# A change to a kernel

A Trainium2 kernel in Tile. Each change is traced through the code before it is run; then its result is given, and at the end why.

## The inputs

From the reference program:

~~~python
D_MODEL = 1024
BATCH = 1
SEQ = 1024
DEPTH = 1
GRID_W = 64
CTX_LEN = 256
N_HEADS = 8
N_KV_HEADS = 2
HEAD_DIM = 64
GQA_GROUP = N_HEADS // N_KV_HEADS
ATT_WIDTH = N_HEADS * HEAD_DIM
KV_WIDTH = N_KV_HEADS * HEAD_DIM
CONV_WIDTH = D_MODEL - ATT_WIDTH
CONV_GROUPS = 8
CONV_K = 3
WINDOW = 128
BLOCK = 128
ROPE_THETA = 10000.0
N_EXPERTS = 16
EC_CAPACITY_FACTOR = 2
D_EXPERT = 1024
EPS = 1e-6
IN_WIDTH = ATT_WIDTH + 2 * KV_WIDTH + 3 * CONV_WIDTH
SPLIT_POINTS = [ATT_WIDTH, ATT_WIDTH + KV_WIDTH, ATT_WIDTH + 2 * KV_WIDTH,
                ATT_WIDTH + 2 * KV_WIDTH + CONV_WIDTH, ATT_WIDTH + 2 * KV_WIDTH + 2 * CONV_WIDTH]
kernel_name = "hybrid_dit_swa_shortconv_ecmoe"
_drawn_inputs = setup_inputs
def setup_inputs(seed: int = 0) -> dict:
    key = jax.random.key(seed)
    ks = jax.random.split(key, 17)
    D = D_MODEL
    nrm = jax.random.normal
    f32 = jnp.float32
    return {
        "x": nrm(ks[0], (BATCH, SEQ, D), f32),
        "c": nrm(ks[1], (BATCH, D), f32),
        "ctx": nrm(ks[2], (BATCH, CTX_LEN, D), f32),
        "c_ctx": nrm(ks[3], (D,), f32),
        "w_ada": nrm(ks[4], (DEPTH, D, 6 * D), f32) * (0.5 * D ** -0.5),
        "b_ada": nrm(ks[5], (DEPTH, 6 * D), f32) * 0.01,
        "g_mix": 1.0 + 0.1 * nrm(ks[6], (DEPTH, D), f32),
        "w_in": nrm(ks[7], (DEPTH, D, IN_WIDTH), f32) * D ** -0.5,
        "conv_w": nrm(ks[8], (DEPTH, CONV_K, CONV_WIDTH), f32) * CONV_K ** -0.5,
        "sink": nrm(ks[9], (DEPTH, N_HEADS), f32),
        "w_out": nrm(ks[10], (DEPTH, D, D), f32) * D ** -0.5,
        "g_ffn": 1.0 + 0.1 * nrm(ks[11], (DEPTH, D), f32),
        "w_router": nrm(ks[12], (DEPTH, D, N_EXPERTS), f32) * D ** -0.5,
        "w_gate": nrm(ks[13], (DEPTH, N_EXPERTS, D, D_EXPERT), f32) * D ** -0.5,
        "w_up": nrm(ks[14], (DEPTH, N_EXPERTS, D, D_EXPERT), f32) * D ** -0.5,
        "w_down": nrm(ks[15], (DEPTH, N_EXPERTS, D_EXPERT, D), f32) * D_EXPERT ** -0.5,
        "g_final": 1.0 + 0.1 * nrm(ks[16], (D,), f32),
    }
def setup_inputs(seed=0):
    import zlib
    import numpy as np
    out = dict(_drawn_inputs(seed))
    spreads = {}
    factors = {'ctx': 3.72, 'b_ada': 4.745, 'sink': 8.0, 'g_ffn': 3.268}
    for name, (base, spread) in spreads.items():
        noise = np.random.default_rng([zlib.crc32(name.encode()), seed]).standard_normal(out[name].shape)
        drawn = base * np.exp(spread * noise) if base else spread * noise
        out[name] = __import__('jax').numpy.asarray(drawn.astype(out[name].dtype))
    for name, factor in factors.items():
        out[name] = (out[name] * factor).astype(out[name].dtype)
    return out
~~~

## The kernel

This version passes the check below. Parts that the changes do not touch are left out, as marked.

~~~python
import math
import numpy as np
import concourse.bass as bass
import concourse.tile as tile
from concourse import mybir
from concourse._compat import with_exitstack
F32 = mybir.dt.float32
F32R = mybir.dt.float32r
BF = mybir.dt.bfloat16
I32 = mybir.dt.int32
AF = mybir.ActivationFunctionType
OP = mybir.AluOpType
AX = mybir.AxisListType
ET = mybir.EngineType
D = 1024
# ... lines 16 to 19 left out
NE = 16
CAP = 128
EPS = 1e-6
NT = S // 128
KC = D // 128
# ... lines 25 to 29 left out
NADD = 6
class Slots:
# ... lines 32 to 36 left out
    def get(self, shape, dtype, name, slot=None):
        assert slot is not None or self.free_list, sorted(self.names.values())
        i = self.free_list.pop(0) if slot is None else slot
        self.count += 1
        self.names[i] = name
        t = self.pool.tile([128, 2048], dtype, tag=f"slot{i}", name=f"{name}_{self.count}")
        return shaped(t, shape), i
    def put(self, *slots):
        for s in slots:
            assert s not in self.free_list
            self.free_list.append(s)
            self.names.pop(s, None)
def shaped(t, shape):
    v = t[:, :math.prod(shape)]
    if len(shape) == 2:
        v = v.rearrange("p (a b) -> p a b", a=shape[0])
    elif len(shape) == 3:
        v = v.rearrange("p (a b c) -> p a b c", a=shape[0], b=shape[1])
    return v
def weave(streams):
    left = [[g, 0.0, total] for g, total in streams]
    while left:
        s = min(left, key=lambda q: q[1] / q[2])
        try:
            s[1] += next(s[0])
        except StopIteration:
            left.remove(s)
def steps(*gens):
    for g in gens:
        yield from g
@with_exitstack
def tile_layer(ctx, tc, x, c, cx, c_ctx, w_ada, b_ada, g_mix, w_in, conv_w, sink, w_out, g_ffn,
               w_router, w_gate, w_up, w_down, g_final, rope, amask, ident_in, triu_in, iota_in, out):
    nc = tc.nc
    consts = ctx.enter_context(tc.tile_pool(name="consts", bufs=1))
    big = ctx.enter_context(tc.tile_pool(name="big", bufs=1))
    work = ctx.enter_context(tc.tile_pool(name="work", bufs=1))
    psum = ctx.enter_context(tc.tile_pool(name="psum", bufs=1, space=bass.MemoryType.PSUM))
    dram = ctx.enter_context(tc.tile_pool(name="dram", bufs=1, space=bass.MemoryType.DRAM))
    ctx.enter_context(tc.manual_schedule(engines={ET.PE}))
    slots = Slots(big, NSLOT)
    x_t = x.rearrange("o (t p) d -> (o t) p d", p=128)
    cx_t = cx.rearrange("o (t p) d -> (o t) p d", p=128)
    out_t = out.rearrange("o (t p) d -> (o t) p d", p=128)
    wada_k = w_ada.rearrange("o (k p) f -> (o k) p f", p=128)
    win_v = w_in.rearrange("o (k p) f -> p (o k) f", p=128)
    wout_v = w_out.rearrange("o (k p) f -> p (o k) f", p=128)
# ... lines 84 to 90 stand in the diff
        return w4(name, shape, dtype, "wm")
    def p2(i, name):
        return psum.tile([128, 2, 512], F32, tag=f"P{i}", name=name)
    def p1(i, name):
        return psum.tile([128, 512], F32, tag=f"C{i}", name=name)
    flip = [0]
    def p1n(name, n=2):
        flip[0] = (flip[0] + 1) % n
        return p1(flip[0], name)
    mm = nc.tensor.matmul
    def load_pair(src, i, name):
        t, s = slots.get((2, D), F32, name)
        nc.sync.dma_start(t, src.rearrange("o (t p) d -> p (o t) d", p=128)[:, 2 * i:2 * i + 2, :])
        return t, s
    wa = []
    def wa_load(k):
        t, s = slots.get((2 * D,), F32, "wa")
        nc.sync.dma_start(t, wada_k[k][:, 0:2 * D])
        wa.append((t, s))
    wa_load(0)
    ident = consts.tile([128, 128], F32, name="ident")
    nc.sync.dma_start(ident, ident_in)
    small = consts.tile([128, 128], F32, name="small")
    nc.sync.dma_start(small[0:8], c.rearrange("o (k p) -> (o k) p", p=128))
    nc.sync.dma_start(small[8:16], c_ctx.rearrange("(k p) -> k p", p=128))
    nc.sync.dma_start(small[16:64], b_ada.rearrange("o (k p) -> (o k) p", p=128))
# ... lines 117 to 127 stand in the diff
    wkv_r, s_wkvr = slots.get((8, 256), F32, "wkvr")
    nc.sync.dma_start(wkv_r, win_v[:, :, QW:768])
    xp = [load_pair(x, i, "xt") for i in range(2)]
    ropet = work.tile([128, NT, 3, 32], F32, tag="early", name="ropet")
    nc.sync.dma_start(ropet, rope)
    ssq = consts.tile([128, 16], F32, name="ssq")
    rstd = consts.tile([128, 16], F32, name="rstd")
    mhalf = consts.tile([128, 1], F32, name="mhalf")
    nc.vector.memset(mhalf, -0.5)
    ntmp = consts.tile([128, 2, 16], F32, name="ntmp")
    ones_b = consts.tile([128, 128], BF, name="ones_b")
    nc.vector.memset(ones_b, 1.0)
    ones_f = consts.tile([128, 1], F32, name="ones_f")
    nc.vector.memset(ones_f, 1.0)
    smallT = consts.tile([128, 92], F32, name="smallT")
    ps = p1n("ps_small")
    nc.tensor.transpose(ps[:, :92], small[:92], ident[:92, :92])
    nc.vector.tensor_copy(smallT, ps[:, :92])
    badaT = smallT[:, 32:64]
    gmixT = smallT[:, 64:72]
    convT_w = smallT[:, 72:84]
    gffnT = smallT[:, 84:92]
    silu_c = consts.tile([128, 16], F32, name="silu_c")
    nc.scalar.activation(silu_c, smallT[:, 0:16], AF.Silu)
    cst = consts.tile([128, 8, 4], F32R, name="cst")
    for j in range(2):
        sl = silu_c[:, 8 * j:8 * j + 8]
# ... lines 155 to 159 left out
    def rsqrt(col):
        a, y = ntmp[:, 0, col:col + 1], rstd[:, col:col + 1]
        nc.gpsimd.tensor_scalar(a, ssq[:, col:col + 1], 1.0 / D, EPS, op0=OP.mult, op1=OP.add)
        nc.gpsimd.tensor_tensor(y, a, mhalf, op=OP.pow)
    def squares(tiles, c0):
        n = len(tiles)
        for i, t in enumerate(tiles):
            nc.scalar.activation(w4("junk"), t, AF.Square, accum_out=ssq[:, c0 + i:c0 + i + 1])
        a = ntmp[:, 0, c0:c0 + n]
        nc.gpsimd.tensor_scalar(a, ssq[:, c0:c0 + n], 1.0 / D, EPS, op0=OP.mult, op1=OP.add)
        nc.gpsimd.tensor_tensor(rstd[:, c0:c0 + n], a, mhalf.to_broadcast([128, n]), op=OP.pow)
    def normed(tiles, c0):
        for i, t in enumerate(tiles):
            nc.vector.tensor_scalar(t, t, rstd[:, c0 + i:c0 + i + 1], None, op0=OP.mult)
# ... lines 174 to 178 left out
    def split(name, src, shape):
        hi, s1 = slots.get(shape, F32R, name + "h")
        lo, s2 = slots.get(shape, F32R, name + "l")
        nc.scalar.copy(hi, src)
        nc.vector.tensor_tensor(lo, src, hi.bitcast(F32), op=OP.subtract)
        return hi, lo, s1, s2
    pm = [p2(0, "pm0"), p2(1, "pm1")]
    for k in range(KC):
        t, s = wa[k]
        hi, s1 = slots.get((2 * D,), F32R, "wah")
        lo, s2 = slots.get((2 * D,), F32R, "wal")
        parts = 1 if k < KC - 1 else 2
        for i in range(parts):
            cols = slice(i * 2 * D // parts, (i + 1) * 2 * D // parts)
            nc.scalar.copy(hi[:, cols], t[:, cols])
            nc.vector.tensor_tensor(lo[:, cols], t[:, cols], hi[:, cols].bitcast(F32), op=OP.subtract)
            for w, first, last in ((hi, k == 0, False), (lo, False, k == KC - 1)):
                for n in range(4 * i // parts, 4 * (i + 1) // parts):
                    mm(pm[n // 2][:4, n % 2, :], cst[:, k, :], w[:, n * 512:(n + 1) * 512], start=first, stop=last)
        slots.put(s, s1, s2)
    mrow = slots.get((4, 512), F32, "mrow")
    for n in range(4):
        (nc.scalar.copy if n % 2 else nc.vector.tensor_copy)(mrow[0][:4, n], pm[n // 2][:4, n % 2, :])
# ... lines 202 to 204 left out
    for j in range(16):
        nc.tensor.transpose(pmT[:, 4 * j:4 * j + 4], mflat[:4, j * 128:(j + 1) * 128], ident[:4, :4])
    slots.put(mrow[1])
    mparts = work.tile([128, 16, 2, 2], F32, tag="sa", name="mparts")
    nc.vector.tensor_copy(mparts.rearrange("p j a b -> p (j a b)"), pmT[:, :64])
    pmTv = work.tile([128, 16, 2], F32, tag="lgT", name="pmTv")
    nc.vector.tensor_tensor(pmTv, mparts[:, :, :, 0], mparts[:, :, :, 1], op=OP.add)
    mshift = consts.tile([128, 8, 2], F32, name="mshift")
    mscale = consts.tile([128, 8, 2], F32, name="mscale")
    for j in (1, 0):
        nc.vector.tensor_tensor(mshift[:, :, j], pmTv[:, 0:8, j], smallT[:, 16:24], op=OP.add)
        nc.vector.tensor_tensor(mscale[:, :, j], pmTv[:, 8:16, j], smallT[:, 24:32], op=OP.add)
        nc.vector.scalar_tensor_tensor(mscale[:, :, j], mscale[:, :, j], 1.0, gmixT, op0=OP.add, op1=OP.mult)
    normed(tiles_of([ctx_tiles]), 8)
    wkv_h, skv1 = slots.get((8, 256), F32R, "wkvh")
    wkv_l, skv2 = slots.get((8, 256), F32R, "wkvl")
    for i in range(2):
        ks = slice(4 * i, 4 * i + 4)
        nc.scalar.copy(wkv_h[:, ks], wkv_r[:, ks])
        nc.vector.tensor_tensor(wkv_l[:, ks], wkv_r[:, ks], wkv_h[:, ks].bitcast(F32), op=OP.subtract)
    slots.put(s_wkvr)
    xp += [load_pair(x, 2 + i, "xt") for i in range(2)]
    sinkb = consts.tile([128, NH], F32, name="sinkb")
    sink8 = consts.tile([128, NH], F32, name="sink8")
    nc.sync.dma_start(sinkb, sink.partition_broadcast(128).rearrange("p o h -> p (o h)"))
    nc.vector.tensor_scalar(sink8, sinkb, -1.0, None, op0=OP.mult)
    def hT_slots(n, name):
        return [slots.get((4, n), F32R, name + a) for a in ("h", "l", "h", "l")]
    def build_hT(tiles, j, hT, k, mem=None):
        n = 128 * len(tiles)
        ps = p1n("ps_xt", 3)
        for i, t in enumerate(tiles):
            nc.tensor.transpose(ps[:, i * 128:(i + 1) * 128], t[:, k * 128:(k + 1) * 128], ident)
# ... lines 238 to 247 stand in the diff
        return hT[2 * g][0][:, kk, tok], hT[2 * g + 1][0][:, kk, tok]
    kcv, s_kc = slots.get((1536,), F32R, "kcv")
    KCx = kcv[:, 0:1024].rearrange("p (a b c) -> p a b c", a=2, b=2)
    VCx = kcv[:, 1024:1536].rearrange("p (a b) -> p a b", a=2)
    vx, s_vx = slots.get((8, 256), F32R, "vx")
    KX, s_kx = zip(*[slots.get((2, S), F32R, "kx") for _ in range(2)])
    def proj_kv(hT, banks, k):
        for i in range(2 * len(banks)):
            hi, lo = hl(hT, k, slice(i * 128, (i + 1) * 128))
            ps = banks[i // 2][:, (i % 2) * 256:(i % 2) * 256 + 256]
            mm(ps, hi, wkv_h[:, k], start=k == 0 and i % 2 == 0, stop=False, skip_group_check=True)
            mm(ps, hi, wkv_l[:, k], start=False, stop=False, skip_group_check=True)
            mm(ps, lo, wkv_h[:, k], start=False, stop=k == KC - 1 and i % 2 == 1, skip_group_check=True)
    def rotary(v, t0, nt, n):
        t12 = w4("t12", (2, nt * n * HD))
        out1, t2 = t12[:, 0], t12[:, 1]
        for i in range(nt):
            m = slice(i * n * HD, (i + 1) * n * HD)
            tab = ropet[:, t0 + i:t0 + i + 1]
            nc.vector.tensor_tensor(out1[:, m].rearrange("p (h d) -> p h d", d=32), v[i].rearrange("p (h d) -> p h d", d=32),
                                    tab[:, :, 0].to_broadcast([128, 2 * n, 32]), op=OP.mult)
            nc.vector.tensor_tensor(t2[:, m].rearrange("p (h d) -> p h d", d=HD), v[i].rearrange("p (h d) -> p h d", d=HD),
                                    tab[:, 0, 1:3].rearrange("p a b -> p (a b)").unsqueeze(1).to_broadcast([128, n, HD]),
                                    op=OP.mult)
        o, t = [q.rearrange("p (h d) -> p h d", d=HD) for q in (out1, t2)]
        nc.vector.tensor_tensor(o[:, :, 0:32], o[:, :, 0:32], t[:, :, 32:64], op=OP.add)
        nc.vector.tensor_tensor(o[:, :, 32:64], o[:, :, 32:64], t[:, :, 0:32], op=OP.add)
        return out1
    def kv_post(bank, vdst, t0, kp):
        v2 = bank.rearrange("p (t c) -> p t c", t=2)
        for i in range(2):
            vin = v2[:, i, 128:256].rearrange("p (a c) -> p a c", a=2)
            vd = vdst[:, i].rearrange("p (a b c) -> p a b c", a=2, b=2)
            nc.scalar.copy(vd[:, :, 0], vin)
            nc.vector.tensor_tensor(vd[:, :, 1], vin, vd[:, :, 0].bitcast(F32), op=OP.subtract)
        if t0 is None:
# ... lines 284 to 288 left out
        hi, lo = [kp[:, a].rearrange("p a (b c) -> p a b c", b=2) for a in range(2)]
        nc.scalar.copy(hi, kin)
        nc.vector.tensor_tensor(lo, kin, hi.bitcast(F32), op=OP.subtract)
        return kp
    def kv_late(half):
        both, s_ = slots.get((2, D), F32R, "kp")
# ... lines 295 to 298 left out
        kps[half, "slot"] = s_
# ... lines 300 to 319 left out
    def wq_split(i):
        g, j = divmod(i, 2)
        if j == 0:
            wq.append([slots.get((4, 512), F32R, "wq" + a) for a in "hl"])
        hi, lo, src = [v[:, 2 * j:2 * j + 2] for v in (wq[g][0][0], wq[g][1][0], wqr[g][0])]
        nc.scalar.copy(hi, src)
        nc.vector.tensor_tensor(lo, src, hi.bitcast(F32), op=OP.subtract)
        if j == 1:
            slots.put(wqr[g][1])
    wqr, kps = [], {}
    def urgent(gen):
        while True:
            with tc.high_priority(offset=1000):
                c = next(gen, None)
            if c is None:
                return
            yield c
    def kv_stream():
        for i in range(3 * KC + LAG):
            n, k = divmod(i, KC)
            if i == 2 * KC:
                slots.put(xp[0][1], xp[1][1])
                hfs, s_hfs = slots.get((4, 512), F32, "hfs")
            if n < 3:
                build_hT(*feeds[n], k, hfs if n == 2 else None)
            m, k = divmod(i - LAG, KC)
            if m >= 0:
                proj_kv(feeds[m][2], banks[m], k)
            yield 1.74 if n else 0.9
            if i == 2:
                norm_tiles(xp[:2], 0)
            if i == 7:
                norm_tiles(xp[2:], 4)
            if i == KC + 1:
                slots.put(ctx_tiles[1])
            if i == KC + LAG:
                slots.put(*[s for _, s in hcT])
                kps["c"] = kv_post(banks[0][0], VCx, None, w4("kp", (2, 4, 128), F32R))
                hT.append(hT_slots(512, "hT"))
                feeds.append(([xp[2 + i // 2][0][:, i % 2] for i in range(4)], 0, hT[1]))
                for g in range(2):
                    r, s_ = slots.get((4, 512), F32, "wqr")
                    nc.sync.dma_start(r, win_v[:, 4 * g:4 * g + 4, 0:QW])
                    wqr.append((r, s_))
            if i == KC + LAG + 4:
                kv_turn(kps["c"], [KCx[:, a] for a in range(2)])
            if i == 2 * KC + 1:
                wq_split(0)
                wq_split(1)
            if i == 3 * KC:
                slots.put(xp[2][1], xp[3][1], s_hfs)
                wq_split(2)
                wq_split(3)
        slots.put(skv1, skv2)
        kv_late(1)
        kv_late(0)
# ... lines 376 to 433 stand in the diff
        half, i = divmod(t, 4)
        ps = p2(1, "ps_q")[:, 0] if t % 2 else p1(3, "ps_q")
        for k in range(KC):
            hi, lo = hl(hT[half], k, slice(i * 128, (i + 1) * 128))
            g, kk = divmod(k, 4)
            mm(ps, hi, wq[g][0][0][:, kk], start=k == 0, stop=False)
            mm(ps, hi, wq[g][1][0][:, kk], start=False, stop=False)
            mm(ps, lo, wq[g][0][0][:, kk], start=False, stop=k == KC - 1)
            yield 0.65
# ... lines 443 to 445 left out
        nc.scalar.activation(qs[:, :, 0, :], tv, AF.Copy, scale=-0.125)
        nc.vector.scalar_tensor_tensor(qs[:, :, 1, :], tv, -0.125, qs[:, :, 0, :].bitcast(F32), op0=OP.mult,
                                       op1=OP.subtract)
        qs_of[t] = qs
    def q_turn(t):
        if t % 2 == 0:
            qT.append(slots.get((2, 8, 128), F32R, "qT"))
        qs = qs_of.pop(t)
        for g in range(2):
            pq = p1n("pq", 3)
            for h in range(4):
                nc.tensor.transpose(pq[:, h * 128:(h + 1) * 128],
                                    qs[:, 4 * g + h].rearrange("p a b -> p (a b)").bitcast(F32), ident)
            nc.scalar.copy(qT[-1][0][:, t % 2, 4 * g:4 * g + 4].rearrange("p a b -> p (a b)"), pq)
    def q_stream():
        for t in range(NT):
            for i, c in enumerate(q_proj(t)):
                yield c
                if t and i == (5 if t == 1 else 5):
                    q_turn(t - 1)
                    yield 0.9
# ... lines 467 to 473 stand in the diff
    mx = consts.tile([128, NT, NH], F32, name="mx")
    esum = consts.tile([128, NT, NH], F32, name="esum")
    rec = consts.tile([128, NT, NH], F32, name="rec")
    prob = {}
    def geometry(b):
        blocks = [t for t in (b - 1, b, b + 1) if 0 <= t < NT]
        return blocks, 128 * (2 + len(blocks))
    def scores(u):
# ... lines 482 to 484 left out
        loc = slice(blocks[0] * 128, (blocks[-1] + 1) * 128)
        sm2, s_sm = slots.get((2, 640), F32, "sm")
        for i in range(2):
            h = 2 * hp + i
            ps = p2(0, "ps_s")
            st = qT[b // 2][0][:, b % 2, h]
            for a in range(2):
                mm(ps[:, 0, 256:512], st, KCx[:, a, kv, :], start=a == 0, stop=a == 1)
            for a in range(2):
                mm(ps[:, 1, 0:W - 256], st, KX[a][:, kv, loc], start=a == 0, stop=a == 1)
            sm = sm2[:, i, :W]
            src = ps.rearrange("p a b -> p (a b)")[:, 256:256 + W]
            dst = sm
            if b == 0:
                mk = maskt.rearrange("p (a b) -> p a b", a=2)[:, :, 0:256]
                dst, src = [v.rearrange("p (a b) -> p a b", a=2) for v in (sm, src)]
            else:
                mk = maskt[:, 0:W]
            nc.vector.tensor_tensor_reduce(dst, src, mk, op0=OP.add, op1=OP.min, scale=1.0,
                                           scalar=sink8[:, h:h + 1], accum_out=mx[:, b, h:h + 1])
            nc.scalar.activation(sm, sm, AF.Exp, bias=mx[:, b, h:h + 1], scale=-1.0,
# ... lines 506 to 508 left out
        hs = slice(2 * hp, 2 * hp + 2)
        r = rec[:, b, hs]
        nc.vector.tensor_tensor(r, sinkb[:, hs], mx[:, b, hs], op=OP.add)
        nc.scalar.activation(r, r, AF.Exp)
        nc.vector.tensor_tensor(r, r, esum[:, b, hs], op=OP.add)
        nc.vector.reciprocal(r, r)
        for i in range(2):
            share = rec[:, b, 2 * hp + i:2 * hp + i + 1]
            if i:
                nc.scalar.activation(sm2[:, i, :W], sm2[:, i, :W], AF.Copy, scale=share)
            else:
                nc.vector.tensor_scalar(sm2[:, i, :W], sm2[:, i, :W], share, None, op0=OP.mult)
        prob[u] = (sm2, s_sm)
    ptf = [0]
    def values(u):
        b, hp = divmod(u, 4)
        kv = hp // 2
# ... lines 526 to 532 stand in the diff
            for a in range(2):
                for n, j in enumerate(js):
                    vt = (VCx[:, j] if j < 2 else vx[:, blocks[j - 2]])[:, kv * 128:(kv + 1) * 128]
                    mm(po, vt, pth[:, a, n * 256:(n + 1) * 256], start=j == 0 and a == 0, stop=j == nb - 1 and a == 1)
        for j0 in range(0, nb, 2):
            js = list(range(j0, min(j0 + 2, nb)))
            n = 256 * len(js)
            ptf[0] ^= 1
            pt = p1(2 + ptf[0], "pt")
            for q, j in enumerate(js):
                for i in range(2):
                    nc.tensor.transpose(pt[:, (2 * q + i) * 128:(2 * q + i + 1) * 128],
                                        sm2[:, i, j * 128:(j + 1) * 128], ident)
            pth = w4("pth", (2, 512), F32R)
            nc.scalar.copy(pth[:, 0, :n], pt[:, :n])
            nc.vector.tensor_tensor(pth[:, 1, :n], pt[:, :n], pth[:, 0, :n].bitcast(F32), op=OP.subtract)
            pending.append((pth, js))
            if len(js) == 2:
                yield
        slots.put(s_sm)
        flush()
        yield
        while pending:
            flush()
        if b // 4 not in attT:
            attT[b // 4] = slots.get((4, 512), F32, "attT")
        up = work.tile([64, 2, 128], F32, tag="up", name="up")
        nc.scalar.copy(up.rearrange("p b c -> p (b c)"), po[64:128])
        pov = po.rearrange("p (b c) -> p b c", b=2)
        for par in range(2):
            dst = attT[b // 4][0][64 * par:64 * par + 64, hp, (b % 4) * 128:(b % 4 + 1) * 128]
            nc.vector.tensor_tensor(dst, pov[:64, par], up[:, par], op=OP.add)
        if b % 2 and hp == 3:
            slots.put(qT[b // 2][1])
    rt = {}
    def router_consts():
        triu = consts.tile([128, 128], BF, name="triu")
# ... lines 570 to 575 stand in the diff
        yield
        pbias = p1(3, "pbias")
        for k in range(KC):
            mm(pbias[:, :NE], b2T[:, k:k + 1].to_broadcast([128, 128]), wr[:, k, :], start=k == 0, stop=k == KC - 1)
        lbias = consts.tile([128, NE], F32, name="lbias")
# ... lines 581 to 593 stand in the diff
                next(g, None)
                if i < 5:
                    yield 1
                if u == 0 and g is sc:
                    yield 1
    cvT = {}
    conv_col = {0: CG0, 1: HV0, 2: BG0}
    conv_w_of = {}
    def conv_load(i):
# ... lines 603 to 605 left out
        raw = wm("wcr", (8, 128))
        c0 = conv_col[part] + f * 128
        nc.sync.dma_start(raw, win_v[:, :, c0:c0 + 128])
        wsp, s_w = slots.get((2, 8, 128), F32R, "wcs")
        nc.scalar.copy(wsp[:, 0], raw)
        nc.gpsimd.tensor_tensor(wsp[:, 1], raw, wsp[:, 0].bitcast(F32), op=OP.subtract)
        conv_w_of[i] = (wsp, s_w)
    def conv():
        st = {}
        conv_load(0)
        for i in range(12):
            f, part = divmod(i, 3)
            conv_load(i + 1)
            wsp, s_w = conv_w_of.pop(i)
            if part == 0:
                st["cg"] = wm("cg", (2, 512))
                st["u"] = wm("u", (S + 2,))
                nc.vector.memset(st["u"][:, 0:1], 0.0)
                nc.vector.memset(st["u"][:, S + 1:S + 2], 0.0)
            for half in range(2):
                ps = p1n("ps_cv")
                for k in range(KC):
                    hi, lo = hl(hT[half], k, slice(0, 512))
                    mm(ps, wsp[:, 0, k], hi, start=k == 0, stop=False)
                    mm(ps, wsp[:, 0, k], lo, start=False, stop=False)
                    mm(ps, wsp[:, 1, k], hi, start=False, stop=k == KC - 1)
                    yield 1
                tok = slice(half * 512, (half + 1) * 512)
                if part == 0:
                    nc.scalar.copy(st["cg"][:, half], ps)
                elif part == 1:
                    nc.vector.tensor_tensor(st["u"][:, 1 + half * 512:1 + (half + 1) * 512], ps, st["cg"][:, half],
                                            op=OP.mult)
                else:
                    if f == 2 and half == 0:
                        cvT[1] = slots.get((2, S), F32, "cvT")
                    dst = st["y"] if f == 0 else cvT[f // 2][0][:, f % 2]
                    nc.vector.tensor_tensor(dst[:, tok], ps, st["y"][:, tok], op=OP.mult)
            slots.put(s_w)
            if i == 2:
                while len(slots.free_list) < 2:
                    yield 1
                cvT[0] = slots.get((2, S), F32, "cvT")
                nc.gpsimd.tensor_copy(cvT[0][0][:, 0], st["y"])
            if part == 1:
                y = st["cg"].rearrange("p a b -> p (a b)")
                u = st["u"]
                nc.gpsimd.tensor_scalar(y, u[:, 0:S], convT_w[:, f:f + 1], None, op0=OP.mult)
                tap = wm("tap", (S,))
                for j in (1, 2):
                    w = convT_w[:, 4 * j + f:4 * j + f + 1]
                    nc.scalar.activation(tap, u[:, j:j + S], AF.Copy, scale=w)
                    nc.gpsimd.tensor_tensor(y, y, tap, op=OP.add)
                st["y"] = y
    def bcast_row(dst, src):
        nc.sync.dma_start(dst, src.partition_broadcast(128))
# ... lines 662 to 664 left out
    def wo_load(i):
        g, n = divmod(i, 2)
        cols = slice(n * 512, (n + 1) * 512)
        r, s_r = slots.get((4, 512), F32, "wor")
        nc.sync.dma_start(r, wout_v[:, 4 * g:4 * g + 4, cols])
        nc.vector.tensor_tensor(r, r, crow["gt1"][:, None, cols].to_broadcast([128, 4, 512]), op=OP.mult)
        wo[g, n] = [r, s_r]
    def wo_split(i):
        r, s_r = wo[divmod(i, 2)]
        wo[divmod(i, 2)] = split("wo", r, (4, 512))
        slots.put(s_r)
    def attended(t, parts):
        half, i = divmod(t, 4)
        if t not in ah_of:
            ah_of[t] = slots.get((2, 8, 128), F32R, "ah")
        ah = ah_of[t][0]
        for k0, n in parts:
            if k0 == 0:
                src = attT[half][0][:, :, i * 128:(i + 1) * 128]
            else:
                src = cvT[(k0 - 4) // 2][0][:, k0 % 2:k0 % 2 + n, t * 128:(t + 1) * 128]
            nc.scalar.copy(ah[:, 0, k0:k0 + n], src)
            nc.vector.tensor_tensor(ah[:, 1, k0:k0 + n], src, ah[:, 0, k0:k0 + n].bitcast(F32), op=OP.subtract)
    def prepare():
        slots.put(s_kc, s_vx, *s_kx)
        crow["a"], crow["sa"] = slots.get((2, D), F32, "rowsA")
        crow["gt1"] = crow["a"][:, 0]
        bcast_row(crow["gt1"], rows_d[0])
        wo_load(0)
        yield 4
        wo_split(0)
        attended(0, ((0, 4),))
        wo_load(1)
        yield 8
        wo_split(1)
        attended(0, ((4, 2),))
# ... lines 701 to 707 stand in the diff
    slots.put(*[s for _, s in hT[1]])
    wo_load(3)
    wo_split(2)
    attended(0, ((6, 2),))
    wo_split(3)
    rowsb, s_rows1 = crow["a"], crow["sa"]
    rowsc, s_rows2 = slots.get((2, D), F32, "rowsB")
# ... lines 715 to 725 stand in the diff
    affh = consts.tile([128, 2, 2, 32], F32, name="affh")
    nc.gpsimd.memset(affh, 0.0)
    aff = consts.tile([128, NT, 32], F32, name="aff")
    nc.vector.memset(aff, 0.0)
    vals = work.tile([128, NT, NE, 8], BF, tag="early", name="vals")
    nc.vector.memset(vals, 0.0)
    res = consts.tile([128, NE], F32, name="res")
    srt = {}
    L = consts.tile([NE, 2, 128], F32, name="L")
# ... lines 735 to 737 left out
    def project(t):
        if t not in ah_of:
            attended(t, ((0, 4), (4, 2), (6, 2)))
        ah, s_ah = ah_of.pop(t)
# ... lines 742 to 744 left out
        h2_of[t] = wm("h2")
        po = p2(t % 2, "po")
        po = [po[:, 0], po[:, 1]]
        def chunk(k, ns):
            hi, lo = ah[:, 0, k], ah[:, 1, k]
            for a, j, first, last in ((hi, 0, k == 0, False), (hi, 1, False, False), (lo, 0, False, k == KC - 1)):
                for n in ns:
                    mm(po[n], a, wo[k // 4, n][j][:, k % 4], start=first, stop=last)
                yield len(ns) * 0.216
        def residual(n):
            cols = slice(n * 512, (n + 1) * 512)
            nc.vector.tensor_tensor(xt[:, cols], po[n], xt[:, cols], op=OP.add)
        def gained(cols):
            nc.vector.tensor_tensor(h2_of[t][:, cols], xt[:, cols], S2[:, cols], op=OP.mult)
        if t < NT - 1:
            for k in range(KC):
                yield from chunk(k, (0, 1))
            slots.put(s_ah)
# ... lines 763 to 766 left out
            if t >= NADD:
                gained(slice(0, D))
        else:
            pump(0)
            for k in range(KC):
                yield from chunk(k, (0,))
                if k % 4 == 3:
                    slots.put(*wo[k // 4, 0][2:])
# ... lines 775 to 778 left out
            gained(slice(0, 512))
            po2 = [po[1], p2(0, "po")[:, 0]]
            for c in range(2):
                cols = slice(512 + 256 * c, 768 + 256 * c)
                for k in range(KC):
                    hi, lo = ah[:, 0, k], ah[:, 1, k]
# ... lines 785 to 931 left out
    def after(load, ins):
        tc.add_manual_dep(load.ins, ins.ins.name,
                          mybir.DependencyInfo(mybir.DependencyClass.Sync, mybir.DependencyReason.DATA), reason="order")
    def pump(keep, most=99):
        got = []
        while todo and len(slots.free_list) > keep and len(got) < most and (todo[0][:2] != ("d", NE - 1) or todo[0][2] < 2 or NE - 2 in issued):
            m, e, kk = todo.pop(0)
            t, s = slots.get((2, D), F32, "raw")
            ld = (nc.sync.dma_start(t, wsrc[m][0, e, kk * 256:(kk + 1) * 256, :].rearrange("(k p) f -> p k f", p=128)))
            if gates.get((m, e, kk)):
                after(ld, gates[m, e, kk])
            got.append(ld)
# ... lines 944 to 961 left out
    def split_rows(m, e, k, parts=(0, 1)):
        t, s = loaded[m, e, k // 2]
        if 0 in parts:
            pair = wpairs.pop(0)
            whl[m, e, k] = slots.get((2, D), F32R, "whl", slot=pair)
        w, pair = whl[m, e, k]
        if 0 in parts:
            nc.scalar.copy(w[:, 0], t[:, k % 2])
# ... lines 970 to 972 left out
        if k % 2:
            if (m, e, k) == ("g", 0, 1):
                xslots.append(s)
            else:
                slots.put(s)
# ... lines 978 to 981 left out
    def beside(t, others):
        clock = 0.0
        for pe in project(t):
            clock += pe
            for other in others:
                while other[0] <= clock:
                    wait = next(other[1], None)
                    other[0] = clock + wait if wait is not None else 1e9
# ... lines 990 to 1007 stand in the diff
            slots.put(attT[0][1])
            slots.free_list.insert(0, slots.free_list.pop())
            pump(2)
    wpairs, xslots, whl = [], [], {}
    def pre_split(ks):
        for k in ks:
            split_rows("g", 0, k, (0,))
    attended(NT - 1, ((0, 4), (4, 2), (6, 2)))
    order_of = tc.manual_schedule(engines={ET.PE, ET.SP, ET.Activation, ET.Pool})
    with order_of:
        slots.put(attT[1][1], cvT[0][1], cvT[1][1])
        nsp = 2
        wpairs += [slots.free_list.pop(0) for _ in range(nsp)]
        beside(NT - 1, [[0.0, before(NT - 1)], [6.5, once(turn_last)], [7.4, once(logits_last)], [9.1, once(turn_third)], [10.0, once(logits_third)], [9.0, once(store_h2, NT - 2)],
                        [3.2, once(pre_split, (0,))], [8.0, once(keep_values, NT - 2)], [8.5, once(pre_split, (1,))]])
        slots.put(*wo[0, 1][2:], *wo[1, 1][2:], s_rows1)
        wpairs += [slots.free_list.pop(0) for _ in range(4 - nsp)]
        GT2 = w4("GT2")
        bcast_row(GT2, rows_d[3])
        with tc.high_priority():
            for _ in steps(route(NT - 1), sort(NT - 1, 1), merges((NT - 1,))):
                pass
        finish_h2(NT - 1)
        slots.put(s_rows2)
        xslots.append(slots.free_list.pop(0))
# ... lines 1033 to 1038 left out
    thr = consts.tile([NE, 1], F32, name="thr")
    nc.vector.tensor_reduce(thr, L[:, lcur[0]], axis=AX.X, op=OP.min)
    pth_ = p1(0, "pthr")
    nc.tensor.transpose(pth_[:, :NE], thr.to_broadcast([NE, 128]), ident[:NE, :NE])
    M = consts.tile([128, NT, 2, NE], BF, name="M")
    pos = work.tile([128, NT, 2, NE], F32, tag="mp", name="pos")
    def place(es):
# ... lines 1046 to 1050 left out
        pf = p1(1, "pf")[:, :NT * 2 * n].rearrange("p (t a e) -> p t a e", t=NT, a=2)
        mm(pf, triu, m, start=True, stop=False)
        for t in range(NT - 1):
            mm(pf[:, t + 1:], ones_b, m[:, t:t + 1].to_broadcast([128, NT - 1 - t, 2, n]), start=False, stop=False)
        above = work.tile([128, NE], BF, tag="got", bufs=2, name="above")[:, :n]
        with nc.allow_low_precision("small counts"):
            nc.vector.tensor_reduce(above, m[:, :, 0].rearrange("p t e -> p e t"), axis=AX.X, op=OP.add)
        mm(pf[:, :, 1], ones_b, above.unsqueeze(1).to_broadcast([128, NT, n]), start=False, stop=True)
        nc.vector.tensor_tensor(pos[:, :, :, es], pf, m, op=OP.mult)
        nc.vector.tensor_tensor(pos[:, :, 0, es], pos[:, :, 0, es], pos[:, :, 1, es], op=OP.add)
    idx = consts.tile([128, NE], I32, name="idx")
    gate_w = consts.tile([128, NE], F32, name="gate_w")
# ... lines 1063 to 1083 left out
    def transpose_split(src, name):
        s = xslots.pop(0)
        dst, _ = slots.get((2, 8, 128), F32R, name, slot=s)
# ... lines 1087 to 1108 left out
    def gather(e):
        xr = wm("xr")
        nc.gpsimd.indirect_dma_start(out=xr, out_offset=None, in_=h2_d[:, :],
                                     in_offset=bass.IndirectOffsetOnAxis(ap=idx[:, e:e + 1], axis=0))
# ... lines 1113 to 1135 left out
    def weighted(e, py):
        y = w4("yt")
        for n in range(2):
            cols = slice(n * 512, (n + 1) * 512)
# ... lines 1140 to 1142 left out
    def down_part(e):
        hTt, s_h = st.pop(e)["hT"]
        py = [p1(2 + n, "py") for n in range(2)]
        yield from expert_mm("d", e, hTt, py)
        xslots.append(s_h)
        if e < NE - 1:
            y = weighted(e, py)
            with tc.manual_schedule(engines={ET.Pool}):
                nc.gpsimd.indirect_dma_start(out=acc_d[:, :],
                                             out_offset=bass.IndirectOffsetOnAxis(ap=idx[:, e:e + 1], axis=0),
# ... lines 1153 to 1161 left out
        for i, _ in enumerate(gen):
# ... lines 1163 to 1184 left out
    last = NE - 1
# ... lines 1186 to 1207 left out
    nc.gpsimd.indirect_dma_start(out=xl, out_offset=None, in_=acc_d[:, :], in_offset=at_last)
# ... lines 1209 to 1228 left out
        py = [p1(2 + n, "py") for n in range(2)]
# ... lines 1230 to 1259 left out
    nc.gpsimd.indirect_dma_start(out=out.rearrange("o t d -> (o t) d"), out_offset=at_last, in_=y, in_offset=None)
def _constants():
# ... lines 1262 to 1275 left out
    ident = np.eye(128, dtype=np.float32)
    triu = np.triu(np.ones((128, 128))).astype(ml_dtypes.bfloat16)
# ... lines 1278 to 1283 left out
def kernel(**inputs):
# ... lines 1285 to 1291 left out
    for name, a in given:
        arrays[f"in_{name}_dram"] = a
        args.append(nc.dram_tensor(f"in_{name}_dram", a.shape, _mybir.dt.from_np(a.dtype), kind="ExternalInput").ap())
    for i, (shape, dtype) in enumerate(_OUTS):
        dt = _mybir.dt.from_np(np.dtype(dtype))
        args.append(nc.dram_tensor(f"out_{i}_dram", shape, dt, kind="ExternalOutput").ap())
# ... lines 1298 to 1302 left out
~~~

## The check

Each version is built for the chip and then run in the instruction-level simulator with its race detector on. The run must end, and the outputs must be finite and agree with the reference within bounds. A version can fail by a data race, a semaphore race, a deadlock, NaN or inf, wrong values, a read of memory that it has not written, or a refusal by the build. The simulator fills memory that was never written with NaN and refuses most reads of bytes that still belong to an earlier tile. Tile gives a tile its slot at its first write; tiles of one tag take their slots in the order in which the code first writes them, while other ready work may be reordered; a deadlock over slots is found when the kernel is built. The race detector takes semaphore waits and drains, with what follows from them, as order. Queue order serves between TensorE's matmuls and transposes, except in the row-tile case below; on another engine it does not order a compute instruction's write after an earlier compute instruction's read, whatever the distance. It also counts as data races, when nothing orders them, two engines on one PSUM bank and 32-partition quadrant, reads included; two matmuls from different row tiles of one tiling mode into one bank and quadrant; and two Pool instructions in which different Q7 cores both read or both write the same 16 partitions, the cores being counted from each operand's start partition. A wait on an engine's compute instruction covers its earlier compute instructions. Most reads of SBUF or PSUM bytes last written under another tensor's name are refused, padding included.

## Change 1, to the kernel above

~~~diff
--- before.py
+++ after.py
@@ -84,7 +84,6 @@
     rows_d = dram.tile([4, D], F32, name="rows_d")
     h2_d = dram.tile([S, D], F32, name="h2_d")
     acc_d = dram.tile([S, D], F32, name="acc_d")
-    msum_d = [dram.tile([128, D], F32, name=f"msum{r}_d") for r in range(4)]
     def w4(name, shape=(1024,), dtype=F32, tag="w4"):
         return shaped(work.tile([128, 1026 if dtype != BF else 2052], dtype, tag=tag, bufs=NW4, name=name), shape)
     def wm(name, shape=(1024,), dtype=F32):
@@ -117,11 +116,6 @@
     nc.sync.dma_start(small[64:72], g_mix.rearrange("o (k p) -> (o k) p", p=128))
     nc.sync.dma_start(small[72:84], conv_w.rearrange("o t (f p) -> (o t f) p", p=128))
     nc.sync.dma_start(small[84:92], g_ffn.rearrange("o (k p) -> (o k) p", p=128))
-    tokid = consts.tile([128, 1], F32, name="tokid")
-    nc.sync.dma_start(tokid, iota_in[:, 128:129])
-    tokrow = consts.tile([128, NT], I32, name="tokrow")
-    for t in range(NADD):
-        nc.vector.tensor_scalar(tokrow[:, t:t + 1], tokid, float(128 * t), None, op0=OP.add)
     for k in range(1, KC):
         wa_load(k)
     ctx_tiles = load_pair(cx, 0, "cxt")
@@ -238,10 +232,7 @@
         hf = mem[:, k % 4] if mem is not None else w4("hf", (n,), tag=("w4", "wm")[k % 2])
         hi, lo = hT[2 * (k // 4)][0][:, k % 4], hT[2 * (k // 4) + 1][0][:, k % 4]
         nc.scalar.activation(hf, ps[:, :n], AF.Identity, scale=mscale[:, k, j:j + 1], bias=mshift[:, k, j:j + 1])
-        if k % 2:
-            nc.vector.tensor_copy(hi, hf)
-        else:
-            nc.scalar.copy(hi, hf)
+        nc.scalar.copy(hi, hf)
         nc.vector.tensor_tensor(lo, hf, hi.bitcast(F32), op=OP.subtract)
     def hl(hT, k, tok):
         g, kk = divmod(k, 4)
@@ -376,58 +367,75 @@
     maskt = work.tile([128, 768], BF, tag="mp", name="maskt")
     nc.sync.dma_start(maskt, amask)
     modv = consts.tile([128, 32], F32, name="modv")
-    def mod_part(r, k, wt):
-        nc.sync.dma_start(wt, wada_k[k][:, (2 + r) * D:(3 + r) * D])
-        nc.scalar.activation(wt, wt, AF.Copy, scale=silu_c[:, k:k + 1])
+    def mod_add(src, k, acc, out=None):
         if k == 0:
-            nc.sync.dma_start(msum_d[r][:, :], wt)
+            nc.vector.tensor_scalar(acc, src, silu_c[:, 0:1], None, op0=OP.mult)
         else:
-            nc.gpsimd.indirect_dma_start(out=msum_d[r][:, :],
-                                         out_offset=bass.IndirectOffsetOnAxis(ap=tokrow[:, 0:1], axis=0),
-                                         in_=wt, in_offset=None, compute_op=OP.add)
-    def mod_stream():
-        yield 4
-        mem = []
-        for k in range(KC):
-            if k in (3, 5):
-                mem.append(slots.get((2, D), F32, "acc"))
-            if k == KC - 1:
-                slots.put(mem.pop(0)[1])
-            for r in range(3):
-                n = len(mem)
-                i = (3 * k + r) % (2 * n + 1)
-                mod_part(r, k, wm("wmod") if i == 2 * n else mem[i // 2][0][:, i % 2])
-                yield 1
-        slots.put(*[s_ for _, s_ in mem])
-    def mod_row(r):
-        wt = wm("wmod")
-        nc.sync.dma_start(wt, msum_d[r][:, :])
-        yield
-        yield
-        pr = p1(2, "prow")
-        for q in range(KC):
-            mm(pr[:, q:q + 1], wt[:, q * 128:(q + 1) * 128], ones_f, start=True, stop=True)
-        v = modv[:, 8 * r:8 * r + 8]
-        nc.vector.tensor_tensor(v, pr[:, 0:8], badaT[:, 8 * r:8 * r + 8], op=OP.add)
+            nc.vector.scalar_tensor_tensor(acc if out is None else out, src, silu_c[:, k:k + 1], acc, op0=OP.mult,
+                                           op1=OP.add)
+    def mod_sums(pr, acc, r, k0=0):
+        n = acc.shape[1] // 128
+        for q in range(n):
+            mm(pr[:, q:q + 1], acc[:, q * 128:(q + 1) * 128], ones_f, start=True, stop=True)
+        c = 8 * r + k0
+        v = modv[:, c:c + n]
+        nc.vector.tensor_tensor(v, pr[:, 0:n], badaT[:, c:c + n], op=OP.add)
         if r == 2:
-            nc.vector.scalar_tensor_tensor(v, v, 1.0, gffnT, op0=OP.add, op1=OP.mult)
-        yield
-        pr = p1(3, "prow")
-        nc.tensor.transpose(pr[:8, :128], v, ident)
+            nc.vector.scalar_tensor_tensor(v, v, 1.0, gffnT[:, k0:k0 + n], op0=OP.add, op1=OP.mult)
+    def mod_row(pr, r):
+        nc.tensor.transpose(pr[:8, :128], modv[:, 8 * r:8 * r + 8], ident)
         row = w4("prow", (128,))
         nc.scalar.copy(row[:8], pr[:8, :128])
         nc.sync.dma_start(rows_d[r].rearrange("(k p) -> k p", p=128), row[:8])
-        yield
-    def mod_late():
-        yield
-        yield
-        for k in range(KC):
-            mod_part(3, k, wm("wmod"))
-            yield
-        for r in (0, 1, 2):
-            yield from mod_row(r)
-        yield from router_consts()
-        yield from mod_row(3)
+    def mod_load(dst, r, k, cols):
+        nc.sync.dma_start(dst, wada_k[k][:, (2 + r) * D + cols.start:(2 + r) * D + cols.stop])
+    def mod_stream():
+        yield 9
+        acc, s_acc = slots.get((2, D), F32, "acc")
+        items = [(k, r) for k in range(KC) for r in (1, 2)]
+        st_, mem = {}, []
+        for i in range(len(items) + 2):
+            if i == 8:
+                mem.append(slots.get((2, D), F32, "acc"))
+            if i < len(items):
+                k, r = items[i]
+                st_[i] = wm("wmod") if not mem or i % 3 == 2 else mem[0][0][:, i % 3]
+                mod_load(st_[i], r, k, slice(0, D))
+            if i > 1:
+                k, r = items[i - 2]
+                mod_add(st_.pop(i - 2), k, acc[:, r - 1])
+            yield 1
+        slots.put(mem[0][1])
+        yield 1
+        pr = p2(0, "prow")
+        for r in (1, 2):
+            mod_sums(pr[:, r - 1], acc[:, r - 1], r)
+        slots.put(s_acc)
+        for r in (1, 2):
+            mod_row(pr[:, r - 1], r)
+    def mod_attention(accp):
+        stage = work.tile([128, 2, 384], F32, tag="early", name="stage")
+        cols = (slice(0, 384), slice(384, 768), slice(768, 1024))
+        items = [(n, k) for n in range(3) for k in range(KC)]
+        def load(i):
+            if i < len(items):
+                n, k = items[i]
+                w = cols[n].stop - cols[n].start
+                mod_load(stage[:, i % 2, :w], 0, k, cols[n])
+        load(0)
+        load(1)
+        yield 4
+        for i, (n, k) in enumerate(items):
+            w = cols[n].stop - cols[n].start
+            src = stage[:, i % 2, :w]
+            last = k == KC - 1
+            mod_add(src, k, accp[:, :w], src if last else None)
+            if last:
+                yield 1
+                mod_sums(accp, src, 0, cols[n].start // 128)
+            load(i + 2)
+            yield 1
+        mod_row(p1(3, "prow"), 0)
     qT = []
     qs_of = {}
     def q_proj(t):
@@ -467,7 +475,7 @@
                 if t == 1 and i in (3, 7):
                     turn_later(i == 3)
                     yield 1.8
-    weave([(urgent(steps(kv_stream(), q_stream())), 95.0), (mod_stream(), 28.0)])
+    weave([(urgent(steps(kv_stream(), q_stream())), 95.0), (mod_stream(), 29.0)])
     for r in wq:
         slots.put(r[0][1], r[1][1])
     attT = {}
@@ -526,7 +534,7 @@
         blocks, W = geometry(b)
         nb = W // 128
         sm2, s_sm = prob.pop(u)
-        po = p2(1, "po_att")[:, 0, 0:256]
+        po = pb[:, 0, 0:256]
         pending = []
         def flush():
             pth, js = pending.pop(0)
@@ -570,6 +578,8 @@
         nc.sync.dma_start(triu, triu_in)
         iota1 = consts.tile([128, 128], F32, name="iota1")
         nc.sync.dma_start(iota1, iota_in[:, 0:128])
+        tokid = consts.tile([128, 1], F32, name="tokid")
+        nc.sync.dma_start(tokid, iota_in[:, 128:129])
         wr = consts.tile([128, 8, NE], F32, name="wr")
         nc.sync.dma_start(wr, w_router.rearrange("o (k p) e -> p (o k) e", p=128))
         b2T, s2T = modv[:, 8:16], modv[:, 16:24]
@@ -581,13 +591,14 @@
         nc.vector.tensor_copy(lbias, pbias[:, :NE])
         nc.vector.tensor_tensor(wr, wr, s2T.unsqueeze(2).to_broadcast([128, KC, NE]), op=OP.mult)
         yield
-        rt.update(triu=triu, iota1=iota1, wr=wr, lbias=lbias)
+        rt.update(triu=triu, iota1=iota1, tokid=tokid, wr=wr, lbias=lbias)
     def attention():
-        late = mod_late()
+        rc = router_consts()
         for u in range(4 * NT + 1):
             if u == 2:
                 q_turn(NT - 1)
-            next(late, None)
+            if 20 <= u < 24:
+                next(rc, None)
             sc = scores(u) if u < 4 * NT else iter(())
             va = values(u - 1) if u else iter(())
             for i, g in enumerate((sc, va, sc, va, va, va)):
@@ -701,7 +712,8 @@
         yield 6
         wo_load(2)
         yield 4
-    weave([(steps(attention(), prepare()), 160.0), (conv(), 161.0)])
+    pb = p2(1, "po_att")
+    weave([(steps(attention(), prepare()), 160.0), (conv(), 161.0), (mod_attention(pb[:, 1]), 45.0)])
     late = [slots.free_list.pop(0) for _ in range(len(slots.free_list))]
     slots.put(*[s for _, s in hT[0]])
     slots.free_list += late
@@ -715,11 +727,13 @@
     GT1, S2, B2 = rowsb[:, 0], rowsb[:, 1], rowsc[:, 0]
     bcast_row(B2, rows_d[1])
     bcast_row(S2, rows_d[2])
-    triu, iota1, wr, lbias = [rt[k] for k in ('triu', 'iota1', 'wr', 'lbias')]
+    triu, iota1, tokid, wr, lbias = [rt[k] for k in ('triu', 'iota1', 'tokid', 'wr', 'lbias')]
     wmem = work.tile([128, 384], F32, tag="mp", name="wmem")
     fold, sign = wmem[:, 0:64], wmem[:, 64:65]
     nc.vector.tensor_tensor(fold, ident[:, 0:64], ident[:, 64:128], op=OP.add)
+    tokrow = consts.tile([128, NT], I32, name="tokrow")
     for t in range(NADD):
+        nc.vector.tensor_scalar(tokrow[:, t:t + 1], tokid, float(128 * t), None, op0=OP.add)
         nc.sync.dma_start(h2_d[t * 128:(t + 1) * 128, :], B2)
     for i in range(4):
         nc.vector.memset(sign[32 * i:32 * i + 32], 1.0 if i % 2 else -1.0)
@@ -990,18 +1004,47 @@
         for other in others:
             for _ in other[1]:
                 pass
+    def last_row():
+        mem, s_ = slots.get((4, 512), F32, "gt2")
+        items = [(n, k) for n in range(2) for k in range(KC)]
+        def load(i):
+            if i < len(items):
+                n, k = items[i]
+                mod_load(mem[:, 1 + i % 3], 3, k, slice(n * 512, n * 512 + 512))
+        for i in range(3):
+            load(i)
+        yield 6
+        for i, (n, k) in enumerate(items):
+            mod_add(mem[:, 1 + i % 3], k, mem[:, 0])
+            load(i + 3)
+            if k == KC - 1:
+                yield 1
+                mod_sums(p1(1, "prow"), mem[:, 0], 3, 4 * n)
+            yield 1.8
+        mod_row(p1(1, "prow"), 3)
+        slots.put(s_)
+        while True:
+            yield 99
+    lrow = last_row()
     def before(t):
         side = [route(t - 1)] if t else []
         if t in batches:
             t0, n = batches[t]
             side += [sort(t0, n), merges(range(t0, t0 + n))]
         return steps(*side)
+    def last_row_part():
+        c = 0.0
+        while c < 10:
+            w = next(lrow)
+            c += w
+            yield w
     def once(f, *args):
         f(*args)
         return
         yield
     for t in range(NT - 1):
-        beside(t, [[0.0, before(t)]])
+        lr = [[0.0, last_row_part()]] if 1 <= t < 5 else []
+        beside(t, [[0.0, before(t)]] + lr)
         if t:
             keep_values(t - 1)
         if t == 4:
~~~

### Trace

1. The diff in order.
   - `msum_d` goes (DRAM).
   - Early `tokid` and `tokrow` go.
   - `build_hT` makes `hi` by `nc.scalar.copy` for every k.
   - `mod_part`, `mod_late` and the old `mod_stream`/`mod_row` go. New are `mod_add` (VectorE), `mod_sums` and `mod_row` (PE), `mod_load` (SP), `mod_stream` (slots, "wm", P0) and `mod_attention` (tag "early", PSUM argument, C3).
   - The first weave's total becomes 29.
   - `po` becomes `pb[:, 0, 0:256]`.
   - `tokid` loads in `router_consts`, which is pumped at u = 20..23.
   - `pb` (P1) is taken before the second weave, which gains a third stream.
   - `tokrow` is built after that weave.
   - `last_row` (one slot, C1) runs beside projections 1..4.

2. Arithmetic. The old code scaled each `wada` chunk by `silu_c[:, k]`, added the chunks in DRAM and summed partitions with `ones_f`. The new `mod_add` writes `src*silu` at k = 0 and adds afterwards.
   - `mod_sums` with lhsT `acc[:, q*128:(q+1)*128]` gives column q of `modv`, as `prow` did.
   - Columns for r=0: starts 0, 384, 768, so k0 = 0, 3, 6 and n = 3, 3, 2, covering 0..7.
   - r=3: k0 = 0, 4 with n = 4 covers 24..31. `badaT` has 32 columns.
   - r=2 adds 1 and multiplies by the matching `gffnT[:, k0:k0+n]`.

   All four rows are complete before each `mod_row`.

3. `mod_stream` slots. Is a slot free when `acc` is taken? After `yield 9` the stream stands at 9/29, so it resumes when the other passes 29.5.
   - kv cost is 8×0.9 = 7.2 by i = 8, then 1.74 each. Step i = 17 (`wq_split(0)`, `wq_split(1)`) comes at about 24.6.
   - Live there at the peak: hT 8, kcv 1, vx 1, KX 2, wkv 2, xp 2, hfs 1, wqr 2, wq 2 = 21. The passing code already reached this, so at least 21 slots exist.
   - `wq_split(1)` puts one back, leaving 20; `acc` makes 21.
   - i = 24 (about 36.8) puts three before taking two.
   - `mem` comes at 17/29, about 55.7, after both kp turns by step order: 16 + qT + 2.
   - With three qT it is 21. The fourth qT falls near 89.6, after `slots.put(mem[0][1])` at 27/29, about 88.

   The count closes on the release of `mem` before that last qT, given the hidden lines hold no other slot.

4. Staging in `mod_stream`. Item i is loaded at trip i and consumed at trip i+2. From i = 8 the target is `mem[0][0][:, i % 3]` or `wm`; item 9 uses column 0 and item 12 reuses it at trip 12, after `mod_add` of 9 at trip 11. Trip 17 ends with item 15. The `wmod` tiles share the tag "wm" with `hf`: could an `hf` wait on a `wmod` whose `mod_add` is traced later? `mod_add` needs its DMA, `silu_c`, earlier `acc` adds and the slots of tiles traced earlier, every `hf` on "wm" among them, never a later PE instruction. No cycle forms.

5. P0 in `mod_stream`. `pr = p2(0, "prow")` is written at 28/29, after the kv stream. Each one-column matmul uses `start=True, stop=True`; the Trainium skill's PSUM page says `first_mm` clears bits over the bank but not data, so columns survive. r=1 and r=2 sit in different banks. `mod_row` transposes over `pr[:8,:128]` after VectorE has read the sums, an overlap in one tile that Tile orders.

6. `pb` and the accumulator. `pb[:, 0]` serves `po`; `pb[:, 1]` is another 2 KiB bank. Does VectorE on bank 1 collide with PE on bank 0? The PSUM page ties collisions to the same bank and quadrant, so no.
   - Operands: `scalar_tensor_tensor` reads `src` from SBUF and `acc` from PSUM in fp32, one PSUM tensor, and writes PSUM or, at k = 7, `src`. This is legal.
   - At the last k the sum goes to SBUF because PE cannot read PSUM; `mod_sums` then writes `accp[:, 0:3]` and VectorE reads it. The next n at k = 0 overwrites by VectorE after that read.
   - All units now share one `po` region: the next unit's `start` matmul overlaps the previous `up` copy and two adds, and Tile orders the overlap.
   - P1's other users are `ps_q` before and `project(1)` after. The printed lines of the weave use P0 and C0..C3 otherwise.

7. `stage` in "early". Bytes: 2×384×4 = 3072, against ropet 8×3×32×4 = 3072. First writes run ropet, stage, vals. ropet's readers are the rotary calls of the first weave, so its release precedes. Double buffering: trip i reads `i % 2`, then `load(i + 2)` rewrites it after `mod_add` and, at k = 7, after `mod_sums`' PE reads.

8. Is `rows_d[0]` written before `prepare` reads it? `mod_attention` yields 4 + 24 + 3 = 31 of 45, a ratio of 0.69. Attention yields 33×5 + 2 = 167 against 160 before `prepare` starts. The write is traced first.
   - The C3 transpose falls between `pt` uses, each transposed and copied without a yield in between. `pbias` likewise shows no yield between matmuls and copy.

9. `router_consts`. Two printed yields, so three `next` calls reach `rt.update`; four are given. `modv[:, 8:24]` was completed in the first weave. `tokid` is loaded there under its own name, and `tokrow` columns 0..5 are written in the same loop as before, ahead of the projections. The old early user of `tokrow` is gone with `mod_part`.

10. `last_row`. The first `next` at t = 1 asserts a free slot. The eight hT slots come back; live by printed lines are wo 8, rows 2, attT 2, cvT 2, ah 1 or 2, so several of 21 remain unless hidden lines take them.
    - Parts: t=1 spends 6 + 3×1.8 = 11.4; t=2 items 3..7, about 10; t=3 items 8..13, 10.8; t=4 items 14 and 15, `mod_row`, `put`, then 99.
    - `beside` exhausts leftovers, so the put precedes `pump(2)` at t = 4 and `rows_d[3]` precedes GT2.
    - Loads use columns 1..3, rewritten after their add; column 0 is rewritten after PE's read.

11. C1 in `last_row`. Could `prow` be taken while another C1 tile is still open in PE order, which would deadlock? `mod_sums` and `mod_row` finish a tile without yielding. The bodies of `route`, `sort` and `merges` are left out, so whether they hold C1 across a yield cannot be seen.

12. `build_hT`. ScalarE writes the same F32R bytes VectorE wrote on odd k, and `lo` still reads them afterwards. It is legal, and Tile supplies the wait.

13. Weighing. No printed fault was found. The riskiest access is VectorE accumulating in `pb[:, 1]` beside PE on `pb[:, 0]`, closed by the separate bank. What remains is slot room at t = 1 and C1 under hidden lines. The forecast is that the version passes.

Verdict before the run: it passes the check (chance of passing: 77 in 100).

### Result

The version passed the check. It also gave the right result on a Trainium2 chip.

## Why change 1 passed

A near version produced NaN or inf:

~~~text
NonfiniteError: rows_d_71 has 131072 nan elements, 100%
~~~

From that version to this one:

~~~diff
--- before.py
+++ after.py
@@ -1014,12 +1014,12 @@
         for i in range(3):
             load(i)
-        yield 8
+        yield 6
         for i, (n, k) in enumerate(items):
             mod_add(mem[:, 1 + i % 3], k, mem[:, 0])
             load(i + 3)
             if k == KC - 1:
-                yield 3
+                yield 1
                 mod_sums(p1(1, "prow"), mem[:, 0], 3, 4 * n)
-            yield 4
+            yield 1.8
         mod_row(p1(1, "prow"), 3)
         slots.put(s_)
@@ -1035,5 +1035,5 @@
     def last_row_part():
         c = 0.0
-        while c < 18:
+        while c < 10:
             w = next(lrow)
             c += w
~~~

The easiest place to break is the pacing of `last_row`. Its final `mod_row(p1(1, "prow"), 3)` is the only printed write of `rows_d[3]`, and it is traced only if the four parts (t = 1 to 4) call `next(lrow)` often enough. `beside` drains each part but not `lrow`: a part ends at `while c < 10`.

In this version the part at t=1 spends 6 + 3×1.8 = 11.4, t=2 items 3 to 7 (10), and t=3 items 8 to 13 (10.8). At t=4, items 14 and 15 reach only 4.6, so `next` runs again, past `mod_row` and the `put`, to `yield 99`.

The near version spends 20, 19, 20 and then 4+4+4+3+4 = 19 against 18. It stops on the last `yield 4`, so `mod_row` never runs. `bcast_row(GT2, rows_d[3])` is still traced. Its 128×1024 read is 131072 elements, the message's count at 100%. The message names `rows_d_71` but no row or reader; the lines that differ pace only `last_row`, and rows 0 to 2 are written by streams that they do not touch, so the row is 3.

The deciding rule is the check's: memory never written holds NaN. Tile orders a read after a traced write but cannot supply an untraced one. The generator count comes from the code.

The trace in hindsight. Step 10 decided it: its counts 11.4, about 10, 10.8, then `mod_row` and `put` recount correctly, and they are exactly what the near version loses. Step 13 nevertheless ranks `pb[:, 1]` as the riskiest access and leaves this count out of its open doubts.

Step 6 is false in "P1's other users are `ps_q` before and `project(1)` after": `p2(1, "pm1")` also comes before, and `p2(t % 2, "po")` takes P1 at every odd t. Step 9's "in the same loop as before" is also false: the diff moves the `tokrow` writes from an early loop of their own into the loop that fills `h2_d`; they still precede the projections.

The run settles the doubts on slot room at t=1 and on C1 in the hidden bodies of `route`, `sort` and `merges`. Step 3's slot sum and step 10's "several of 21 remain" rested on left-out lines; `NSLOT` is not printed.

To carry over. When work moves into a generator pumped by a cost budget, add up the yields per pump and confirm that the statement after the last yield is reached before the code that reads its output.
